# A change to a kernel

A Trainium2 kernel in Tile. Each change is traced through the code before it is run; then its result is given, and at the end why.

## The inputs

From the reference program:

~~~python
D_MODEL = 1024
BATCH = 1
SEQ = 256
DEPTH = 2
RNN_WIDTH = 1024
RNN_BLOCKS = 16
RNN_CONV = 4
LRU_C = 8.0
NSA_HEADS = 16
NSA_KV_HEADS = 4
HEAD_DIM = 64
GQA_REP = NSA_HEADS // NSA_KV_HEADS
CMP_BLOCK = 32
CMP_STRIDE = 16
CMP_HIDDEN = 128
SLC_BLOCK = 64
SLC_TOPK = 4
WINDOW = 256
Q_CHUNK = 64
FORCE_BONUS = 1.0e4
ROPE_THETA = 500000.0
ROPE_DIM = HEAD_DIM // 4
SC_WIDTH = D_MODEL
SC_CONV = 3
D_FF = 2816
FFN_CONV = 3
EPS = 1e-6
NEG = -1e30
AB_SPLITS = (RNN_WIDTH, RNN_WIDTH, NSA_HEADS * HEAD_DIM) + (NSA_KV_HEADS * HEAD_DIM,) * 6 + (3 * NSA_HEADS,)
AB_IN = sum(AB_SPLITS)
AB_MIX = RNN_WIDTH + NSA_HEADS * HEAD_DIM
GRID_W = 64
CTX_LEN = 256
MIX_W = D_MODEL
POOL_W = MIX_W // 2
POOL_GROUPS = 4
POOL_WINDOWS = (2, 4, 8, 16)
POOL_GC = POOL_W // POOL_GROUPS
MLA_HEADS = 8
QK_NOPE = 64
QK_ROPE = 32
V_HEAD = 64
Q_LORA = D_MODEL // 4
KV_LORA = D_MODEL // 4
IN_W = POOL_W + Q_LORA + KV_LORA + QK_ROPE
ROPE_AXIS = QK_ROPE // 2
ROPE_BASE = 10000.0
Q_BLOCK = 128
def setup_inputs(seed=0):
    out = dict(first_inputs(seed))
    for name, value in second_inputs(seed + 1).items():
        if name != "x":
            out[name + "_2"] = value
    return out
def setup_inputs(seed=0):
    import zlib
    import numpy as np
    out = dict(_drawn_inputs(seed))
    spreads = {}
    factors = {'norm_ffn_post': 3.023,
     'lru_b_r': 8.0,
     'lru_b_i': 6.581,
     'cmp_pe_k': 8.0,
     'cmp_pe_v': 7.321,
     'sc_conv_b': 5.784,
     'ffn_conv_b': 3.211,
     'ctx_2': 8.0,
     'c_ctx_2': 8.0,
     'ada_b_2': 3.625,
     'pool_scale_2': 50.67,
     'q_norm_2': 8.0,
     'q_up_2': 8.0,
     'kv_norm_2': 8.0,
     'kv_up_2': 5.479,
     'hy_conv_b_2': 8.0,
     'hy_fb1_2': 6.082,
     'hy_fb2_2': 5.454,
     'hy_fb3_2': 3.773,
     'hy_freq_2': 8.0}
    for name, (base, spread) in spreads.items():
        noise = np.random.default_rng([zlib.crc32(name.encode()), seed]).standard_normal(out[name].shape)
        drawn = base * np.exp(spread * noise) if base else spread * noise
        out[name] = __import__('jax').numpy.asarray(drawn.astype(out[name].dtype))
    for name, factor in factors.items():
        out[name] = (out[name] * factor).astype(out[name].dtype)
    return out
~~~

## The kernel

This version passes the check below. Parts that the changes do not touch are left out, as marked.

~~~python
import math
from contextlib import ExitStack
import numpy as np
import concourse.bass as bass
import concourse.bacc as bacc
import concourse.tile as tile
from concourse import mybir
from concourse.bass_utils import run_bass_kernel_spmd
F32 = mybir.dt.float32
F32R = mybir.dt.float32r
BF16 = mybir.dt.bfloat16
I32 = mybir.dt.int32
AF = mybir.ActivationFunctionType
ALU = mybir.AluOpType
AX = mybir.AxisListType
PSUM = bass.MemoryType.PSUM
T = 256
D = 1024
FF = 2816
SLOT = 2048
RING = 4
# ... lines 22 to 27 stand in the diff
    f = np.float32
    k = {}
    t = np.arange(T)
    inv = (500000.0 ** (-np.arange(8) / 8.0)).astype(f)
    ang = (t.astype(f)[:, None] * inv[None, :]).astype(f).astype(np.float64)
    c = np.ones((128, T)); s = np.zeros((128, T)); rot = np.zeros((128, 128))
    for b in (0, 64):
        for i in range(8):
            c[b + i] = c[b + 8 + i] = np.cos(ang[:, i])
            s[b + i] = s[b + 8 + i] = np.sin(ang[:, i])
            rot[b + 8 + i, b + i] = -1.0
            rot[b + i, b + 8 + i] = 1.0
    k["k_rc"], k["k_rs"], k["k_rot"] = c.astype(f), s.astype(f), rot.astype(f)
    sw = np.zeros((128, 128))
    for i in range(128):
        sw[(i + 64) % 128, i] = 1.0
    k["k_swap"] = sw.astype(f)
    k["k_ident"] = np.eye(128, dtype=f)
    k["k_mask"] = np.where(np.arange(128)[None, :] <= np.arange(128)[:, None], 0.0, NEG).astype(f)
    n = np.arange(15)
    ok = (16 * n + 31)[None, :] <= t[:, None]
    k["k_cmask"] = np.where(ok, 0.0, NEG).astype(f)
    k["k_cone"] = ok.astype(f)
    c = np.ones((96, T)); s = np.zeros((96, T)); rot = np.zeros((96, 96))
    inv = (10000.0 ** (-np.arange(0, 16, 2) / 16.0)).astype(f)
    for ax, pos in ((0, t // 64), (1, t % 64)):
        ang = (pos.astype(f)[:, None] * inv[None, :]).astype(f).astype(np.float64)
# ... lines 55 to 62 left out
    for g, win in enumerate((2, 4, 8, 16)):
# ... lines 64 to 75 left out
    Gr = np.cos(ph.T) * np.where(fr == 0, 1.0, 2.0)[:, None] / 512
    Gi = -np.sin(ph.T) * 2.0 / 512
    Gi[0] = alt / 512
    k["k_four"] = np.concatenate([C, S1, Gr, Gi]).astype(f)
    tt = np.linspace(0.0, 1.0, T, dtype=f)[:, None]
    wa = (f(2.0 * math.pi / T) * t.astype(f))[:, None]
    bands = np.linspace(1e-4, 15, 16, dtype=f)[None, :]
    ba = (bands * wa).astype(f).astype(np.float64)
    k["k_z"] = np.ascontiguousarray(np.concatenate([tt, np.cos(ba), -np.sin(ba)], axis=-1).astype(f).T)
    deltas = np.abs(np.linspace(math.log(1e-2) / 1.5, math.log(1e-2) / 0.3, D, dtype=f))
    dec = np.exp((-tt * deltas[None, :]).astype(f).astype(np.float64))
    r = np.zeros((128, 128 + 128 + 64 + 8))
    r[:, 0:128] = np.arange(128)[None, :]
    r[:, 128:256] = np.arange(128)[:, None] < np.arange(128)[None, :]
    r[:, 256:320] = (np.arange(8)[None, :] < np.arange(8)[:, None]).reshape(1, 64)
    r[:, 320:328] = np.arange(8)[None, :]
    k["k_moe"] = r.astype(f)
    k["k_dec"] = dec.astype(f)
    return k
class Op:
    def __init__(self, f=None, h=None, l=None):
        self.f, self.h, self.l = f, h, l
    def v(self, fn):
        if self.f is not None:
            return Op(f=fn(self.f))
        return Op(h=fn(self.h), l=fn(self.l))
class Unit:
# ... lines 103 to 109 stand in the diff
        nc = self.nc
        P = lambda name, bufs, **kw: ctx.enter_context(tc.tile_pool(name=name, bufs=bufs, **kw))
        self.const = P("const", 1)
        self.resid = P("resid", 2)
# ... lines 114 to 120 stand in the diff
        self.rows = D_("rows", 4)
        self.accp = D_("accp", 2)
        self.t8 = D_("t8", 1)
        self.sm = D_("sm", 2)
        self.vecs = D_("vecs", 4)
# ... lines 126 to 132 stand in the diff
        nc.gpsimd.memset(self.eps6, 1e-6)
        self.eps5 = self.const.tile([128, 1], F32, name="eps5")
        nc.gpsimd.memset(self.eps5, 1e-5)
    def nm(self, s):
        self.n += 1
        return f"{s}{self.n}"
    def dma(self, out, src, eng=None):
        if eng is None:
            self.tc.keep_in_program_order(self.nc.sync.dma_start(out, src))
        else:
            eng.dma_start(out, src)
    def cload(self, name, shape, src=None, pool=None, eng=0):
        t = (pool or self.const).tile(shape, F32, name=self.nm(name))
        self.dma(t, self.a[name] if src is None else src, self.nc.scalar if eng == 0 else eng)
        return t
    def ps(self):
        return self.psp.tile([128, 512], F32, tag="ps", name=self.nm("ps"))
    def tn(self, w):
        return self.tiny.tile([128, w], F32, tag=f"tiny{w}", name=self.nm("tiny"))
    def mm(self, out, L, R, start, stop):
        mm = self.nc.tensor.matmul
        if L.f is not None:
            mm(out, L.f, R.f, start=start, stop=stop)
        else:
            mm(out, L.h, R.h, start=start, stop=False)
            mm(out, L.l, R.h, start=False, stop=False)
            mm(out, L.h, R.l, start=False, stop=stop)
    def split(self, src, shape, pool, tag):
        h, l = (pool.tile([128] + shape, F32R, tag=tag + t, name=self.nm(t)) for t in "hl")
        self.nc.scalar.copy(h, src)
        self.nc.vector.tensor_tensor(l, src, h.bitcast(F32), op=ALU.subtract)
        return Op(h=h, l=l)
    def add(self, units, mods=(), lo=0.08, hi=0.85):
        mods, at = list(mods), 0.0
        total = sum(u.weight for u in mods) or 1.0
        for i, u in enumerate(units):
            while mods and i >= len(units) * (lo + (hi - lo) * (at + mods[0].weight / 2) / total):
                at += mods[0].weight
                self.stream.append(mods.pop(0))
            self.stream.append(u)
        self.stream += mods
    def start(self):
        for i, u in enumerate(self.stream):
            if u.run is not None or not u.pieces:
                self.order.append((u, None, True))
# ... lines 178 to 194 stand in the diff
            for ps, src in u.src:
# ... lines 196 to 204 stand in the diff
            u, p, last = self.order[self.ns]
            if u.v is None:
                return
            if u.run is not None:
                self.mods(1)
                continue
            elif p is not None:
                if self.live >= n:
                    return
                view, shape = p
# ... lines 215 to 227 stand in the diff
        self.ahead()
        while self.order[self.nt][0].run is not None:
            self.nt += 1
        assert self.nt < self.ns
        op = self.order[self.nt][1]
        self.order[self.nt] = None
        self.nt += 1
        return op
    def done(self, n=1, ahead=True):
        self.live -= n
        if ahead:
            self.ahead()
    def pieces(self, n):
        for _ in range(n):
            op = self.take()
            yield op
            self.done()
    def raw(self):
        self.ahead()
# ... lines 247 to 255 stand in the diff
        jp, q = jn // 2, n // 128
        view = {"T": lambda v: v.rearrange("p j (q c) -> p j q c", c=128),
                "N": lambda v: v}[how]
        shape = [jp, n] if how == "N" else [jp, q, 128]
        return [Unit(wv[:, j:j + jn, c0:c0 + n], [jn, n], [(lambda v, b=b: view(v[:, b:b + jp, :]), shape) for b in (0, jp)])
                for j in range(0, 8, jn)]
    def rowu(self, w):
        pc = [(lambda v, i=i: v[:, i, :], [D]) for i in range(2)]
        return [Unit(w[:, i:i + 2, :], [2, D], pc) for i in range(0, w.shape[1], 2)]
    def chunk(self, w, c, vecs, fin, bias=None, mul=None, pool=None):
        nc, wv = self.nc, w.rearrange("(j p) n -> p j n", p=128)
        st = {}
        def run(j0):
            def go(v):
                if j0 == 0:
                    self.flush(keep=1)
                    st["acc"] = [self.accp.tile([128, D], F32, tag="acc", name=self.nm("acc")) for _ in vecs]
                for j in range(2):
                    for s, acc in zip(vecs, st["acc"]):
                        sc = self.col(s)[:, j0 + j:j0 + j + 1]
                        if j0 + j == 0:
                            nc.vector.tensor_scalar(acc, v[:, j, :], sc, None, op0=ALU.mult)
                        else:
                            self.last = nc.vector.scalar_tensor_tensor(acc, v[:, j, :], sc, acc, op0=ALU.mult, op1=ALU.add)
                if j0 == 6:
                    if bias is not None:
                        acc = st["acc"][0]
                        nc.gpsimd.tensor_tensor(acc[0:1, :], acc[0:1, :], st["b"], op=ALU.add)
                    self.fin.append(lambda: fin(*st.pop("acc"), *([st["g"]] if bias is not None else [])))
            return go
        def also():
            st["b"] = self.vecs.tile([128, D], F32, tag="brow", name=self.nm("b"), bufs=1)[0:1]
            self.dma(st["b"], bias)
            st["g"] = (pool or self.rows).tile([128, D], F32, tag="row", name=self.nm("G"))
            if mul is not None:
                self.dma(st["g"], self.bcast(mul))
        return [Unit(wv[:, j:j + 2, c * D:(c + 1) * D], [2, D], run=run(j), weight=len(vecs), also=also if j == 6 and bias is not None else None) for j in range(0, 8, 2)]
    def flush(self, keep=0):
        while len(self.fin) > keep:
            self.fin.pop(0)()
    def acc_cols(self, acc, bias, name, fast=False):
        nc = self.nc
        t = self.const.tile([128, 8], F32, name=self.nm(name))
        if fast:
            ps = self.ps()
# ... lines 301 to 312 left out
    def acc_row(self, acc):
        out = []
        for h in range(2):
            ps = self.ps()
            self.nc.tensor.matmul(ps, self.onesb, acc[:, h * 512:h * 512 + 512], start=True, stop=True)
            out.append((slice(h * 512, h * 512 + 512), ps))
# ... lines 319 to 325 left out
    def params(self, *items, func=None, eng=None):
        n = sum(s.shape[0] for it in items for s in it[1:])
        rows = self.vecs.tile([128, 128], F32, tag="prow", name=self.nm("prow"))[:n]
# ... lines 329 to 335 left out
    def col(self, name):
        group, r, n = self.par[name]
        if "cols" not in group:
# ... lines 339 to 341 left out
            if group["func"] is None:
# ... lines 343 to 355 left out
        acc = self.tn(1)
# ... lines 357 to 362 left out
    def transposed(self, x):
        out = []
        for g in range(2):
# ... lines 366 to 369 left out
            out.append(ps)
        return out
    def affine_hT(self, hT, m, banks, A, B):
        nc = self.nc
        ms = slice(m * 128, m * 128 + 128)
        for g, ps in enumerate(banks):
# ... lines 376 to 386 left out
    def rows_T(self, xs, norm=None, post=None):
        banks = []
        for m in range(2):
            if post:
                post(m)
            banks.append(self.transposed(norm(xs[m]) if norm else xs[m]))
# ... lines 393 to 405 left out
    def defer(self, *steps):
        self.later.append(list(steps))
    def step(self):
        for s in list(self.later):
            s.pop(0)()
            if not s:
                self.later.remove(s)
    def drain(self):
        while self.later:
            self.step()
    def proj_T(self, nq, hT, evac):
        pss = [self.ps() for _ in range(nq // 2)]
        jp = 8 // nq
        for k, op in enumerate(self.pieces(nq)):
# ... lines 420 to 425 left out
        for i, ps in enumerate(pss):
            evac(2 * i, 2, ps)
    def proj_N(self, n, hT, pss, ops=4):
        jp = 8 // ops
        for k, op in enumerate(self.pieces(ops)):
# ... lines 431 to 436 left out
    def out_rows(self, acts, pss, first, last, tail=0):
# ... lines 438 to 442 left out
        for i, w in enumerate(self.pieces(n)):
# ... lines 444 to 499 left out
    def end(self, tail):
# ... lines 501 to 533 left out
    def ffn(self, hT, sp, conv, early=None):
        nc = self.nc
        acc = None
        nb = len(FFB)
        S = [{} for _ in FFB]
        def gate(i):
            c0, cn = FFB[i]
            fn = cn // 128
            gs = sp.tile([128, 4, T], F32, tag="gs", name=self.nm("gs"), bufs=2)
            S[i]["g"] = gs
            if conv is not None:
                w = self.col(f"conv{conv}")
                cw, cb = w[:, :66].rearrange("p (k q) -> p k q", k=3), w[:, 66:88]
            def ev(q0, n, ps):
                if conv is None:
# ... lines 549 to 560 left out
        def up(i):
            fn = FFB[i][1] // 128
            gs = S[i]["g"]
            gh = sp.tile([128, 4, T], F32R, tag="gh", name=self.nm("gh"), bufs=2)
            gl = sp.tile([128, 4, T], F32R, tag="gl", name=self.nm("gl"), bufs=2)
# ... lines 566 to 579 left out
        for i in range(1, nb):
# ... lines 581 to 586 left out
            if acc is None:
# ... lines 588 to 591 left out
        self.flush()
# ... lines 593 to 603 left out
    def mixer_c(self, hT, sp):
# ... lines 605 to 626 left out
        for k, ev in enumerate((ev_cg, ev_v, ev_bg)):
            for h in range(2):
                self.proj_T(4, hT, lambda q0, n, ps: ev(h * 4 + q0, n, ps))
        self.flush()
        self.preload(AF.Sqrt)
        acc = self.acc4()
# ... lines 633 to 656 left out
    def ab_setup(self, sp, lp, lru):
        nc, a = self.nc, self.a
        bd = []
        for n in ("lru_w_r", "lru_w_i"):
            t = lp.tile([128, 8, 128], F32, name=self.nm("bd"))
            nc.gpsimd.memset(t, 0.0)
            bd.append(t)
# ... lines 664 to 673 left out
        def third():
            for i, n in enumerate(("cmp_pe_k", "cmp_pe_v")):
                self.dma(perow[16 * i:16 * i + 16, :], a[n][0].rearrange("(a e) d -> a (e d)", e=2))
            for i, n in enumerate(("cmp_wk2", "cmp_wk2", "cmp_wv2")):
# ... lines 678 to 682 left out
    def lru_params(self, sp):
# ... lines 684 to 686 left out
        ab, e, s, s2, r = (sp.tile([128, 8], F32, name=f"sp{i}") for i in range(5))
        nc.vector.scalar_tensor_tensor(ab, lam, -1.0, lam, op0=ALU.mult, op1=ALU.max)
        nc.scalar.activation(e, ab, AF.Exp, scale=-1.0)
# ... lines 690 to 697 left out
        nc.vector.tensor_scalar(ab, lam, -1.0, 0.0, op0=ALU.mult, op1=ALU.max)
        nc.vector.scalar_tensor_tensor(r, r, 2.0, ab, op0=ALU.mult, op1=ALU.add)
# ... lines 700 to 703 left out
    def mixer_ab(self, hT, sp, lru_stack, lp):
# ... lines 705 to 753 left out
        for h in range(2):
            cs = []
            self.proj_T(4, hT, lambda q0, n, ps: cs.append(conv(4 * h + q0, n, ps)))
            lru(h, cs)
        cst = ExitStack()
        cp = cst.enter_context(tc.tile_pool(name=self.nm("cmp"), bufs=1))
# ... lines 760 to 762 left out
        def compress(which, ps):
            kc2 = self.sm.tile([128, 4, T], F32, tag="xn", name=self.nm("kc2"))
            rw = cp.tile([128, 2, T], F32, tag="rw", name=self.nm("rw"), bufs=2)
            hid = cp.tile([128, 60], F32, tag="hid", name=self.nm("hid"), bufs=2)
# ... lines 767 to 782 left out
            def hidden():
# ... lines 784 to 795 left out
                self.freed()
# ... lines 797 to 807 left out
        self.proj_T(4, hT, lambda q0, n, ps: kv.append(compress(q0 // 2, ps)))
# ... lines 809 to 816 left out
        def kpair(br):
            def ev(q0, n, ps):
                raw = cp.tile([128, 2, T], F32, tag="kraw", name=self.nm("kraw"), bufs=2)
                nc.scalar.copy(raw, pairs(ps, 2))
                def swapped():
                    ps = self.ps()
                    nc.tensor.matmul(pairs(ps, 2), swap, kk[0][:, :, br, :], start=True, stop=True)
                    nc.scalar.copy(kk[1][:, :, br, :], pairs(ps, 2))
                self.defer(lambda: self.rope_T(kk[0][:, :, br, :], raw, rot, C, S, 2, T), swapped)
            return ev
        self.proj_T(2, hT, kpair(0))
        pss = [self.ps(), self.ps()]
        self.proj_N(256, hT, pss, 2)
        self.step()
        for m in range(2):
            nc.scalar.copy(vv[:, m, 0, :], pss[m][:, :256])
        self.proj_T(2, hT, kpair(1))
        pss = [self.ps(), self.ps()]
        self.proj_N(304, hT, pss)
        self.step()
        for m in range(2):
            nc.scalar.copy(vv[:, m, 1, :], pss[m][:, :256])
            nc.scalar.activation(gates[:, m, :], pss[m][:, 256:304], AF.Tanh, scale=0.5)
        nc.vector.tensor_scalar(gates, gates, 0.5, 0.5, op0=ALU.mult, op1=ALU.add)
        def ev_gr(q0, n, ps):
            g = self.sm.tile([128, 512], F32, tag="pn", name=self.nm("g"))
            nc.scalar.activation(g, ps, AF.Gelu_apprx_tanh)
            y = hsc[:, q0:q0 + n, :]
            nc.vector.tensor_tensor(y, y, pairs(g, n), op=ALU.mult)
        for h in range(2):
            self.proj_T(4, hT, lambda q0, n, ps: ev_gr(h * 4 + q0, n, ps))
# ... lines 848 to 854 stand in the diff
        acc = self.acc4()
        acts = self.pair_ops(hsc, 8) + self.pair_ops(oT, 8)
        self.out_rows(acts, acc, True, True, TAIL)
        return acc
    def nsa(self, qT, kk, vv, kcmp, vcmp, gates, rot, C, S):
        nc, a = self.nc, self.a
        with self.tc.tile_pool(name=self.nm("nsa"), bufs=1) as ap:
            oT = self.t8.tile([128, 8, T], F32, tag="hTl", name="oT")
            cm = ap.tile([128, 2, 15], F32, name="cm")
            co = ap.tile([128, 2, 15], F32, name="co")
            nc.scalar.dma_start(cm, a["k_cmask"].rearrange("(m p) n -> p m n", p=128))
            nc.scalar.dma_start(co, a["k_cone"].rearrange("(m p) n -> p m n", p=128))
            mkf = self.sm.tile([128, 128], F32, tag="diag", name="mkf", bufs=1)
            nc.scalar.dma_start(mkf, a["k_mask"])
            mk = ap.tile([128, 2, 128], BF16, name="mk")
            idb = ap.tile([128, 128], BF16, name="idb")
            nc.vector.tensor_copy(mk, mkf[:, None, :].to_broadcast([128, 2, 128]))
            nc.vector.tensor_copy(idb, self.ident)
            pc = ap.tile([128, 2, 16, 15], F32, name="pcmp")
            for m in range(2):
                p = pc[:, m]
                mx, sm = self.tn(16), self.tn(16)
                bc = lambda t: t[:, :, None].to_broadcast([128, 16, 15])
                for s in range(2):
                    hp = slice(s * 64, s * 64 + 64)
                    ps = self.ps()
# ... lines 881 to 899 left out
            P, pT, cT, po = {}, {}, {}, {}
# ... lines 901 to 903 left out
            def scores(n):
                i, s, g, k = where(n)
                hp = slice(s * 64, s * 64 + 64)
                for m in range(2):
# ... lines 908 to 912 left out
                    p = ap.tile([128, 2, kn], F32, tag=f"P{m}", name=self.nm("P"), bufs=2)
# ... lines 914 to 922 left out
                    P[n, m] = p
            def transposes(n):
                i, s, g, _ = where(n)
                pt = [self.ps(), self.ps()]
                for m in range(2):
                    p = P.pop((n, m))
# ... lines 929 to 934 left out
                c = ap.tile([16, 256], F32, tag="cT", name=self.nm("cT"), bufs=1)
# ... lines 936 to 940 left out
            def values(n):
# ... lines 942 to 945 left out
                t, c = pT.pop(n), cT.pop(n)
# ... lines 947 to 951 left out
                if s == 1:
                    nc.vector.tensor_copy(oT[:, i, :], po.pop(i)[:, 0:T])
# ... lines 954 to 963 left out
    def mods2(self, l):
# ... lines 965 to 987 left out
        md["units"] = [self.chunk(w, c, both if c < 2 else ["c_2"], fins[c],
                                  *([brow[:, c, :], None, self.keep if l and c == 5 else None] if c in (2, 5) else [])) for c in range(6)]
# ... lines 990 to 1009 left out
    def mla_units(self):
# ... lines 1011 to 1013 left out
        out.append(Unit(a["k_band"].rearrange("g (m p) n -> p (g m) n", p=128), [8, 256]))
        out.append(Unit(a["pool_w_2"][0].rearrange("g c n -> c g n"), [4, 128]))
        out.append(Unit(a["q_up_2"][0].rearrange("(j p) n -> p j n", p=128), [2, 768]))
# ... lines 1017 to 1067 left out
    def ctx_part(self, cx, md):
        def first():
            self.flush()
# ... lines 1071 to 1075 left out
    def pool_mla(self, hT, sp):
# ... lines 1077 to 1083 left out
        ap = att.enter_context(self.tc.tile_pool(name=self.nm("att"), bufs=1))
# ... lines 1085 to 1125 left out
        sc = 96.0 ** -0.5
        P, pT, po = {}, {}, {}
        def scores(h):
            for m in range(2):
                ps = self.ps()
                nc.tensor.matmul(ps, qT[:, h, m * 128:(m + 1) * 128], kT[:, h, :], start=True, stop=True)
                p = ap.tile([128, 512], F32, tag="P", name=self.nm("P"), bufs=4)
                mx, sm = self.tn(1), self.tn(1)
                nc.vector.tensor_reduce(mx, ps, axis=AX.X, op=ALU.max)
                nc.vector.tensor_scalar(mx, mx, -sc, None, op0=ALU.mult)
                nc.scalar.activation(p, ps, AF.Exp, bias=mx, scale=sc, accum_out=sm)
                nc.vector.reciprocal(sm, sm)
                nc.vector.tensor_scalar(p, p, sm, None, op0=ALU.mult)
                P[h, m] = p
        def transposes(h):
            t = self.sm.tile([128, 4, T], F32, tag="xn", name=self.nm("pT"))
            for m in range(2):
                p, pt = P.pop((h, m)), self.ps()
# ... lines 1144 to 1148 left out
        def values(h):
# ... lines 1150 to 1152 left out
            t = pT.pop(h)
            for kt in range(4):
                nc.tensor.matmul(o, vN[:, kt, h * 64:(h + 1) * 64], t[:, kt, :], start=kt == 0, stop=kt == 3)
            if h % 2:
                nc.scalar.copy(yT[:, 4 + h // 2, :], po.pop(h // 2)[:, :T])
# ... lines 1158 to 1166 left out
        for _ in range(4):
            self.freed()
        att.close()
        self.flush()
        self.preload(AF.Sqrt)
        acc = self.acc4()
# ... lines 1173 to 1184 left out
    def hy_setup(self, sp):
# ... lines 1186 to 1191 left out
        for i, n in enumerate(("hy_fb1_2", "hy_fb2_2", "hy_fb3_2", "hy_freq_2")):
# ... lines 1193 to 1196 left out
        w = self.col("hy")
# ... lines 1198 to 1200 left out
        self.hy = w1, fb, z, cw, cb, sk, alt
    def hyena(self, hT, sp):
        nc, a = self.nc, self.a
        w1, fb, z, cw, cb, sk, alt = self.hy
# ... lines 1205 to 1230 left out
        def layer(i):
# ... lines 1232 to 1234 left out
            y = sp.tile([64, T], F32, tag="fy", name=self.nm("fy"), bufs=2)
# ... lines 1236 to 1243 left out
            hid.append(y)
        hs, K, Y, vn = {}, {}, {}, {}
        def taps(h):
            cs = slice(h * 512, h * 512 + 512)
            hs[h] = [self.sm.tile([128, 2, 512], F32, tag="xn", name=self.nm("hs")) for _ in range(2)]
            for m in range(2):
                s, d = hs[h][0][:, m, :], hs[h][1][:, m, :]
                pss = []
                for k in range(2):
# ... lines 1253 to 1255 left out
                    pss.append(ps)
# ... lines 1257 to 1264 left out
            K[h] = k = sp.tile([128, 5, 512], F32, tag="K", name=self.nm("K"))
# ... lines 1266 to 1332 left out
        acc = self.acc4()
# ... lines 1334 to 1336 left out
        for _ in range(3):
            self.freed()
        self.flush()
        self.preload(AF.Sqrt)
        self.out_rows(acts[4:], acc, False, True, TAIL)
        return acc
    def expert_units(self, wg, wu, wd):
        out = []
        for b in range(7):
            c0 = b * 512
            out.append((self.blk(wg, c0, 512, "N") + self.blk(wu, c0, 512, "N"),
                        self.rowu(wd[c0:c0 + 512, :].rearrange("(i p) n -> p i n", p=128))))
        return out
    def moe_units(self, wg, wu, wd, experts):
        bl = [b for e in experts for b in self.expert_units(wg[e], wu[e], wd[e])]
        out = list(bl[0][0])
        for k in range(1, len(bl)):
            out += bl[k][0] + bl[k - 1][1]
        return out + bl[-1][1]
    def moe(self, xs, md, gb, post):
        nc, a, tc = self.nc, self.a, self.tc
        if post:
            for m in range(2):
                post(m)
            self.end(TAIL)
        self.dense.close()
# ... lines 1363 to 1370 stand in the diff
        below = kc[:, 256:320].rearrange("p (e f) -> p e f", e=8)
        tri = one.tile([128, 128], BF16, name="tri")
        oneb = one.tile([128, 128], BF16, name="oneb")
        nc.vector.tensor_copy(tri, kc[:, 128:256])
        nc.vector.memset(oneb, 1.0)
        rw = one.tile([128, 8, 8], F32, name="rw")
        nc.scalar.dma_start(rw, a["router_w_2"][0].rearrange("(j p) e -> p j e", p=128))
        G = md["G_2"]
        acc = one.tile([128, 2, D], F32, name="acc")
        row = [self.rowb(a[n][1, 0], wk, t, bufs=1) for n, t in (("ln_g_2", "yh"), ("ln_b_2", "yl"))]
        def start(m):
            nc.vector.scalar_tensor_tensor(acc[:, m], xs[m], math.sqrt(2.0), row[0], op0=ALU.mult, op1=ALU.mult)
            nc.vector.scalar_tensor_tensor(acc[:, m], row[1], math.sqrt(2.0), acc[:, m], op0=ALU.mult, op1=ALU.add)
        gate = one.tile([128, 2, 8], F32, name="gate")
        pos = one.tile([128, 2, 8], F32, name="pos")
        selb = one.tile([128, 2, 8], BF16, name="selb")
        uT = [f32(wk, [8, 128], "xh") for _ in range(2)]
        for m in range(2):
            for g, ps in enumerate(self.transposed(xs[m])):
                for i in range(4):
                    j = 4 * g + i
                    o, p = uT[m][:, j, :], ps[:, i * 128:(i + 1) * 128]
                    if i % 2:
                        nc.scalar.activation(o, p, AF.Identity, scale=A[:, j:j + 1], bias=B[:, j:j + 1])
                    else:
                        nc.vector.tensor_scalar(o, p, A[:, j:j + 1], B[:, j:j + 1], op0=ALU.mult, op1=ALU.add)
        for m in range(2):
# ... lines 1398 to 1400 left out
            lg, rk, ex = (one.tile([128, 8], F32, tag=t, name=self.nm(t), bufs=2) for t in ("lg", "rk", "ex"))
            nc.vector.tensor_copy(lg, ps[:, 0:8])
            other, own = lg[:, None, :].to_broadcast([128, 8, 8]), lg[:, :, None].to_broadcast([128, 8, 8])
            gt = f32(one, [8, 8], "gt", bufs=2)
            eq = f32(one, [8, 8], "eq", bufs=2)
# ... lines 1406 to 1433 left out
        def overfull():
# ... lines 1435 to 1438 left out
            gt = f32(one, [8, 8], "gt", bufs=2)
# ... lines 1440 to 1457 left out
        def gather(pcol):
            got = {}
            def first():
                S = f32(wk, [2, 128], "S")
                for m in range(2):
                    nc.vector.tensor_scalar(S[:, m, :], slots, pcol(m), None, op0=ALU.is_equal)
# ... lines 1464 to 1482 left out
        def project(xT):
            ps = self.ps()
            for k, op in enumerate(self.pieces(4)):
# ... lines 1486 to 1501 left out
        def down(op, po, b):
            for i, w in enumerate(self.pieces(4)):
                for h in range(2):
                    self.mm(po[h], op.v(lambda t: t[:, i, :]), w.v(lambda t: t[:, sl(h)]), b == 0 and i == 0, b == 6 and i == 3)
        def scatter(po, st, gcol):
            yh = wk.tile([128, D], F32R, tag="yh", name=self.nm("yh"), bufs=1)
            yl = wk.tile([128, D], F32R, tag="yl", name=self.nm("yl"), bufs=1)
# ... lines 1509 to 1521 left out
        def experts(pcols, gcols):
# ... lines 1523 to 1525 left out
            prev = None
            for e in range(len(pcols)):
                po = None
                nxt = None
                for b in range(7):
                    gs = gate_up(g["xT"])
                    if prev:
                        down(*prev[:3])
                        if prev[2] == 6:
                            self.defer(scatter(prev[1], *prev[3:]))
                    if po is None:
                        po = [self.ps(), self.ps()]
                    prev = (hidden_T(gs), po, b, g["st"], gcols[e])
                    if b == 3 and e + 1 < len(pcols):
                        nxt = gather(pcols[e + 1])
                        self.defer(*nxt[1:])
                if nxt:
                    g = nxt[0]
            down(*prev[:3])
            scatter(prev[1], *prev[3:])()
            self.drain()
        wg, wu, wd = a["moe_gate_2"][0], a["moe_up_2"][0], a["moe_down_2"][0]
        self.defer(overfull, lambda: start(0), lambda: start(1))
        rows = [self.rowb(a[n][1, 1], one, n) for n in ("ln_g_2", "ln_b_2")]
        experts([lambda m, e=e: pos[:, m, e:e + 1] for e in range(8)], [lambda m, e=e: gate[:, m, e:e + 1] for e in range(8)])
        n_over = nc.values_load(eki[0:1, 4:5], min_val=0, max_val=3)
        with tc.For_i(0, n_over, 1):
# ... lines 1553 to 1560 stand in the diff
                nc.vector.tensor_copy(posk[:, k], posk[:, k + 1])
                nc.vector.tensor_copy(gatek[:, k], gatek[:, k + 1])
                nc.vector.tensor_copy(eki[:, k:k + 1], eki[:, k + 1:k + 2])
        for m in range(2):
            x = acc[:, m]
            st = self.tiny.tile([128, 2, 6], F32, tag="bn", name=self.nm("bn"))
            for h in range(2):
                nc.vector.bn_stats(st[:, h, :], x[:, sl(h)])
            self.normalize(x, st)
            for r, op in zip(rows, (ALU.mult, ALU.add)):
                nc.vector.tensor_tensor(x, x, r, op=op)
            nc.sync.dma_start(a["out"][0, m * 128:(m + 1) * 128, :], x)
def body(ctx, tc, a, stages):
    K = Kern(ctx, tc, a)
    nc = tc.nc
    has = lambda *n: any(s in stages for s in n)
    md = [None] * 4
    rows = lambda v: v.rearrange({1: "(r p) -> r p", 2: "k (r p) -> (k r) p", 3: "l k (r p) -> (l k r) p"}[len(v.shape)], p=128)
    if has("ab", "ffn0", "sc", "ffn1"):
        md[0], md[1] = K.mods1(0), K.mods1(1)
    if has("mla", "ffn2", "hy", "moe"):
        md[2], md[3] = K.mods2(0), K.mods2(1)
    def params(n):
        names = set(K.par)
        if n == 0:
            if has("mla", "ffn2", "hy", "moe"):
                K.params(("c_2", rows(a["c_2"])), ("c_ctx", rows(a["c_ctx_2"])), func=AF.Silu)
            if has("ffn0"):
                K.params(("conv0", rows(a["ffn_conv_w"][0]), rows(a["ffn_conv_b"][0])))
            if has("sc"):
                K.params(*[(n, rows(a[n][0])) for n in ("sc_conv_w", "sc_conv_b")])
        else:
            if has("ffn1"):
                K.params(("conv1", rows(a["ffn_conv_w"][1]), rows(a["ffn_conv_b"][1])))
            if has("mla", "ffn2", "hy", "moe"):
                K.params(("ada_b", rows(a["ada_b_2"])), ("ln_g", rows(a["ln_g_2"])))
                K.params(("ln_b", rows(a["ln_b_2"])), *[(n, rows(a[n + "_2"][0])) for n in ("q_norm", "kv_norm", "pool_scale") if has("mla")])
            if has("hy"):
                K.params(("hy", *[rows(a[n][0]) for n in ("hy_conv_w_2", "hy_conv_b_2", "hy_skip_2")]))
        names = [n for n in K.par if n not in names]
        K.defer(lambda: [K.col(n) for n in names])
    if md[0]:
        K.params(("c", rows(a["c"])), func=AF.Silu)
    place = {"ab0": [(0, 0), (0, 1)], "ab": [(0, 2), (0, 3), (0, 4)], "ffn0": [(0, 5), (1, 0), (1, 1), (1, 2), (1, 3)],
             "sc": [(1, 4)], "ffn1": [(2, 0), (2, 1), (1, 5), (2, 2)],
             "mla": [(2, 3), (2, 4)], "ffn2": [(2, 5), (3, 0), (3, 1), (3, 2), (3, 3)], "hy": [(3, 4), (3, 5)], "moe": []}
    uses = {"ab": (0, (0, 1, 2)), "ffn0": (0, (3, 4, 5)), "sc": (1, (0, 1, 2)), "ffn1": (1, (3, 4, 5)), "mla": (2, (0, 1, 2)),
            "ffn2": (2, (3, 4, 5)), "hy": (3, (0, 1, 2)), "moe": (3, (3, 4, 5))}
    need = {(l, c) for s, (l, cs) in uses.items() if s in stages for c in cs}
    first = next(s for s in STAGES if s in stages)
    early, seen = [], False
    for s in ["ab0"] + list(STAGES):
        seen = seen or s == first or (s == "ab0" and first == "ab")
        if not seen:
            early += [c for c in place[s] if c in need]
            place[s] = []
    chunks = lambda cs: [u for l, c in cs if (l, c) in need for u in md[l]["units"][c]]
    K.add([], chunks(early + (place["ab0"] if "ab" in stages else [])))
    ctx_early = "ffn1" in stages and "mla" in stages
# ... lines 1620 to 1625 stand in the diff
        more = []
        if s == "ab":
            u, more = K.ab_units()
        elif s == "ffn0":
            u = K.ffn_units(*ffn(0))
        elif s == "sc":
            u = K.sc_units()
        elif s == "ffn1":
            u = K.ffn_units(*ffn(1), K.ctx_units() if ctx_early else [])
        elif s == "mla":
            u, more = K.mla_units()
        elif s == "ffn2":
            u = K.ffn_units(a["ffn_gate_2"][0], a["ffn_up_2"][0], a["ffn_down_2"][0])
        elif s == "hy":
            u = K.hy_units()
        else:
            u = K.moe_units(a["moe_gate_2"][0], a["moe_up_2"][0], a["moe_down_2"][0], range(8))
        k = len(u) + (16 if s == "ab" else 12 if s == "mla" else 0)
# ... lines 1644 to 1649 stand in the diff
        params(1)
    K.ident = K.cload("k_ident", [128, 128])
    K.preload(AF.Silu)
    xs = []
    for m in range(2):
        x = K.resid.tile([128, D], F32, tag="x", name=f"x0_{m}")
        xs.append(x)
        if "ab" in stages:
            K.at[4 + m] = [lambda m=m: K.dma(xs[m], a["x"][0, m * 128:(m + 1) * 128, :])]
        else:
            nc.scalar.dma_start(x, a["x"][0, m * 128:(m + 1) * 128, :])
    K.start()
    if md[0]:
        K.params(*[(n, rows(a[n])) for n in ("mod_b", "norm_mix_pre", "norm_ffn_pre")], eng=nc.scalar)
        K.col("c")
        K.col("mod_b")
    if "ab" not in stages:
        K.drain()
# ... lines 1668 to 1675 stand in the diff
            p(m)
    def enter(md, A, B, norm=None, gb=None):
        if A not in md or B not in md:
            K.ahead(0)
        banks = K.rows_T(xs, norm, post)
        if post:
            K.flush()
        else:
            with tc.issue_after(K.last.ins):
                K.flush()
        A, B = md[A], md[B]
        if gb:
            A, B = K.fold(gb, A, B)
        hT = K.affine2(banks, A, B)
        if post:
            K.end(TAIL)
        return hT
    def affine(l, k):
        rows = K.ln_rows(l, k)
# ... lines 1695 to 1704 stand in the diff
        K.ahead(0)
# ... lines 1706 to 1724 stand in the diff
        for m in range(2):
            t = K.sm.tile([128, D], F32, tag="xn", name=K.nm("ctx"))
            nc.scalar.dma_start(t, a["ctx_2"][0, m * 128:(m + 1) * 128, :])
            cx.append(t)
# ... lines 1729 to 1741 stand in the diff
        for f in K.ctx_part(cx, md[2]):
# ... lines 1743 to 1770 stand in the diff
        K.flush()
        K.drain()
        K.moe(xs, md[3], gb, post)
        return
    done(post)
    if stages[-1] in ("mla", "ffn2", "hy"):
        l, k = {"mla": (0, 0), "ffn2": (0, 1), "hy": (1, 0)}[stages[-1]]
        K.ln_affine(xs, K.ln_rows(l, k))
    K.dense.close()
    for m in range(2):
        nc.sync.dma_start(a["out"][0, m * 128:(m + 1) * 128, :], xs[m])
INPUTS = [
    "x", "c", "mod_w", "mod_b", "norm_mix_pre", "norm_mix_post", "norm_ffn_pre", "norm_ffn_post", "ab_w_in",
    "ab_conv_w", "ab_conv_b", "lru_w_r", "lru_b_r", "lru_w_i", "lru_b_i", "lru_lam", "cmp_pe_k", "cmp_pe_v",
    "cmp_wk1", "cmp_wk2", "cmp_wv1", "cmp_wv2", "ab_w_out", "sc_w_in", "sc_conv_w", "sc_conv_b", "sc_w_out",
    "ffn_w_gate", "ffn_w_up", "ffn_conv_w", "ffn_conv_b", "ffn_w_down", "c_2", "ctx_2", "c_ctx_2", "ada_w_2",
    "ada_b_2", "ln_g_2", "ln_b_2", "mix_in_w_2", "pool_w_2", "pool_scale_2", "q_norm_2", "q_up_2", "kv_norm_2",
    "kv_up_2", "mix_out_w_2", "ffn_gate_2", "ffn_up_2", "ffn_down_2", "hy_in_w_2", "hy_conv_w_2", "hy_conv_b_2",
    "hy_fw1_2", "hy_fb1_2", "hy_fw2_2", "hy_fb2_2", "hy_fw3_2", "hy_fb3_2", "hy_fout_2", "hy_freq_2", "hy_skip_2",
    "hy_out_w_2", "router_w_2", "moe_gate_2", "moe_up_2", "moe_down_2",
]
STAGES = ("ab", "ffn0", "sc", "ffn1", "mla", "ffn2", "hy", "moe")
def kernel(**inputs):
    nc = bacc.Bacc("TRN2", target_bir_lowering=False, num_devices=1)
    arrays = {n: np.ascontiguousarray(inputs[n]) for n in INPUTS}
    arrays.update(shape_constants())
    a = {n: nc.dram_tensor(n, v.shape, mybir.dt.from_np(v.dtype), kind="ExternalInput").ap() for n, v in arrays.items()}
    a["out"] = nc.dram_tensor("out", (1, T, D), F32, kind="ExternalOutput").ap()
    with tile.TileContext(nc) as tc, ExitStack() as ctx:
        body(ctx, tc, a, STAGES)
    r = run_bass_kernel_spmd(nc, [arrays], core_ids=[0])
    return r.results[0]["out"]
~~~

## The check

Each version is built for the chip and then run in the instruction-level simulator with its race detector on. The run must end, and the outputs must be finite and agree with the reference within bounds. A version can fail by a data race, a semaphore race, a deadlock, NaN or inf, wrong values, a read of memory that it has not written, or a refusal by the build. The simulator fills memory that was never written with NaN and refuses most reads of bytes that still belong to an earlier tile. Tile gives a tile its slot at its first write; tiles of one tag take their slots in the order in which the code first writes them, while other ready work may be reordered; a deadlock over slots is found when the kernel is built. The race detector takes semaphore waits and drains, with what follows from them, as order. Queue order serves between TensorE's matmuls and transposes, except in the row-tile case below; on another engine it does not order a compute instruction's write after an earlier compute instruction's read, whatever the distance. It also counts as data races, when nothing orders them, two engines on one PSUM bank and 32-partition quadrant, reads included; two matmuls from different row tiles of one tiling mode into one bank and quadrant; and two Pool instructions in which different Q7 cores both read or both write the same 16 partitions, the cores being counted from each operand's start partition. A wait on an engine's compute instruction covers its earlier compute instructions. Most reads of SBUF or PSUM bytes last written under another tensor's name are refused, padding included.

## Change 1, to the kernel above

~~~diff
--- before.py
+++ after.py
@@ -22,6 +22,7 @@
 AHEAD = 6
 TAIL = 2
 MRING = 4
+WIDE = {}
 FFB = [(512 * i, 512) for i in range(5)] + [(2560, 256)]
 NEG = -1.0e30
 def shape_constants():
@@ -103,7 +104,7 @@
     def __init__(self, src, shape, pieces=(), run=None, weight=1, also=None):
         self.src = src if isinstance(src, list) else [(slice(0, 128), src)]
         self.shape, self.pieces, self.run, self.weight, self.also = shape, pieces, run, weight, also
-        self.v = None
+        self.v = self.home = None
 class Kern:
     def __init__(self, ctx, tc, a):
         self.ctx, self.tc, self.nc, self.a = ctx, tc, tc.nc, a
@@ -114,7 +115,9 @@
         self.tiny = P("tiny", 4)
         self.psp = P("psp", 8, space=PSUM)
         self.keep = P("keep", 1)
-        self.ring = P("ring", RING)
+        self.ring = P("ring", 1)
+        self.free = [(self.ring, f"u{i}") for i in range(RING)]
+        self.more, self.upto, self.out = [], 0, []
         self.spl = P("spl", AHEAD)
         self.dense = ExitStack()
         D_ = lambda name, bufs: self.dense.enter_context(tc.tile_pool(name=name, bufs=bufs))
@@ -126,7 +129,7 @@
         self.n = 0
         self.stream, self.order, self.fin, self.later, self.par = [], [], [], [], {}
         self.at = {}
-        self.nl = self.nf = self.ns = self.nt = self.live = 0
+        self.nl = self.ns = self.nt = self.live = 0
         self.onesb = self.const.tile([128, 128], F32, name="onesb")
         nc.gpsimd.memset(self.onesb, 1.0)
         self.eps6 = self.const.tile([128, 1], F32, name="eps6")
@@ -178,17 +181,23 @@
             else:
                 self.order += [(u, p, k == len(u.pieces) - 1) for k, p in enumerate(u.pieces)]
         self.load()
-    def slot(self):
-        pool = self.ring if (self.nl - self.base) % self.nring < RING else self.mring
-        return pool.tile([128, SLOT], F32, tag="u", name=self.nm("u"))
+    def widen(self, stack, n, upto):
+        pool = stack.enter_context(self.tc.tile_pool(name=self.nm("wide"), bufs=1))
+        self.more, self.upto = [(pool, f"v{i}") for i in range(n)], upto
+        self.load()
     def load(self):
-        while self.nl < len(self.stream) and self.nl - self.nf < self.nring:
+        while self.nl < len(self.stream):
+            slots = self.more if self.more and self.nl < self.upto else self.free
+            if not slots:
+                return
             for f in self.at.pop(self.nl, ()):
                 f()
             u = self.stream[self.nl]
             if u.also:
                 u.also()
-            t = self.slot()
+            u.home = (slots, slots.pop(0))
+            pool, tag = u.home[1]
+            t = pool.tile([128, SLOT], F32, tag=tag, name=self.nm("u"))
             v = t[:, :math.prod(u.shape)]
             if len(u.shape) == 2:
                 v = v.rearrange("p (a b) -> p a b", a=u.shape[0])
@@ -196,9 +205,9 @@
                 self.dma(v[ps], src)
             u.v = v
             self.nl += 1
-    nring, base = RING, 0
-    def freed(self):
-        self.nf += 1
+    def freed(self, u=None):
+        slots, slot = (u or self.out.pop(0)).home
+        slots.append(slot)
         self.load()
     def ahead(self, n=AHEAD):
         while self.ns < len(self.order):
@@ -215,13 +224,13 @@
                 self.order[self.ns] = (u, self.split(view(u.v), shape, self.spl, "w"), last)
                 self.live += 1
                 if last:
-                    self.freed()
+                    self.freed(u)
             self.ns += 1
     def mods(self, n):
         while n and self.ns < len(self.order) and self.order[self.ns][0].run is not None and self.order[self.ns][0].v is not None:
             u = self.order[self.ns][0]
             u.run(u.v)
-            self.freed()
+            self.freed(u)
             self.ns += 1
             n -= 1
     def take(self):
@@ -247,9 +256,10 @@
         while self.order[self.nt][0].run is not None:
             self.nt += 1
         assert self.nt < self.ns and self.order[self.nt][1] is None
-        v = self.order[self.nt][0].v
+        u = self.order[self.nt][0]
+        self.out.append(u)
         self.nt += 1
-        return v
+        return u.v
     def blk(self, w, c0, n, how="T"):
         wv = w.rearrange("(j p) n -> p j n", p=128)
         jn = 8 if n <= 256 else 4
@@ -848,7 +858,6 @@
         self.drain()
         cst.close()
         lru_stack.close()
-        print('ab cmp closed', tile.free_sbuf_bytes_per_partition(self.tc))
         oT = self.nsa(qT, kk, vv, kcmp, vcmp, gates, rot, C, S)
         self.flush()
         self.preload(AF.Sqrt)
@@ -1363,8 +1372,7 @@
         A, B = self.fold(gb, md["A_2"], md["B_2"])
         P = lambda n, bufs: self.ctx.enter_context(tc.tile_pool(name=n, bufs=bufs, reuse_waits="tile"))
         one, wk = P("mone", 1), P("mwk", 2)
-        self.mring = P("mring", MRING)
-        self.nring, self.base = RING + MRING, self.nl - RING
+        self.widen(self.ctx, MRING, len(self.stream))
         f32 = lambda pool, shape, tag, **kw: pool.tile([128] + shape, F32, tag=tag, name=self.nm(tag), **kw)
         kc = self.cload("k_moe", [128, 328], pool=one)
         slots, eids = kc[:, 0:128], kc[:, 320:328]
@@ -1553,8 +1561,7 @@
             ev = nc.values_load(eki[0:1, 0:1], engines=(mybir.EngineType.SP,), min_val=0, max_val=7)
             dyn = lambda w: [w[bass.ds(ev, 1), :, :].rearrange("o k n -> (o k) n")]
             self.stream = self.moe_units(dyn(wg), dyn(wu), dyn(wd), [0])
-            self.order, self.held, self.nl, self.nf, self.ns, self.nt = [], [], 0, 0, 0, 0
-            self.base = 0
+            self.order, self.nl, self.ns, self.nt, self.upto = [], 0, 0, 0, len(self.stream)
             self.start()
             experts([lambda m: posk[:, 0, m, :]], [lambda m: gatek[:, 0, m, :]])
             for k in range(3):
@@ -1620,6 +1627,7 @@
     if "mla" in stages and not ctx_early:
         K.add(K.ctx_units())
     ffn = lambda i: (a["ffn_w_gate"][i], a["ffn_w_up"][i], a["ffn_w_down"][i])
+    ends = {}
     for s in STAGES:
         if s not in stages:
             continue
@@ -1644,6 +1652,7 @@
         m = chunks(place[s])
         k = round(len(m) * len(u) / k)
         K.add(u, m[:k])
+        ends[s] = max(i for i, v in enumerate(K.stream) if v.run is None) + 1
         K.stream += m[k:] + more
     if "ab" not in stages:
         params(0)
@@ -1668,8 +1677,10 @@
     stack = lambda: ExitStack()
     pool = lambda st, n: st.enter_context(tc.tile_pool(name=n, bufs=1))
     post = None
-    def open_stage():
+    def open_stage(s):
         K.stage = ExitStack()
+        if s in WIDE:
+            K.widen(K.stage, WIDE[s], ends[s])
         return pool(K.stage, K.nm("stage"))
     def done(p):
         for m in range(2):
@@ -1695,10 +1706,9 @@
         K.defer(*[lambda m=m, r=r, op=op: nc.vector.tensor_tensor(xs[m], xs[m], r, op=op)
                   for m in range(2) for r, op in zip(rows, (ALU.mult, ALU.add))])
     if "ab" in stages:
-        sp = open_stage()
+        sp = open_stage("ab")
         lst = stack()
         lp = pool(lst, "lru")
-        print('ab start', tile.free_sbuf_bytes_per_partition(tc))
         hooks = K.ab_setup(sp, lp, [rows(a[n][0]) for n in ("ab_conv_w", "ab_conv_b", "lru_b_r", "lru_b_i", "lru_lam")])
         for i, f in zip((10, 11, 13, 14, 16, 40), hooks + (lambda: params(0), lambda: params(1))):
             K.at[i] = [f]
@@ -1706,19 +1716,19 @@
         hT = enter(md[0], "A_m", "B_m", K.rms)
         acc = K.mixer_ab(hT, sp, lst, lp)
         post = K.post_rms(xs, acc, md[0]["G_m"])
-        print('stage end', tile.free_sbuf_bytes_per_partition(tc)); K.stage.close(); print('closed', tile.free_sbuf_bytes_per_partition(tc))
+        K.stage.close()
     if "ffn0" in stages:
-        sp = open_stage()
+        sp = open_stage("ffn0")
         hT = enter(md[0], "A_f", "B_f", K.rms)
         acc = K.ffn(hT, sp, 0)
         post = K.post_rms(xs, acc, md[0]["G_f"])
-        print('stage end', tile.free_sbuf_bytes_per_partition(tc)); K.stage.close(); print('closed', tile.free_sbuf_bytes_per_partition(tc))
+        K.stage.close()
     if "sc" in stages:
-        sp = open_stage()
+        sp = open_stage("sc")
         hT = enter(md[1], "A_m", "B_m", K.rms)
         acc = K.mixer_c(hT, sp)
         post = K.post_rms(xs, acc, md[1]["G_m"])
-        print('stage end', tile.free_sbuf_bytes_per_partition(tc)); K.stage.close(); print('closed', tile.free_sbuf_bytes_per_partition(tc))
+        K.stage.close()
     mst = stack()
     cx = []
     def context():
@@ -1729,13 +1739,13 @@
     if "mla" in stages:
         K.mla_setup(pool(mst, "mla"))
     if "ffn1" in stages:
-        sp = open_stage()
+        sp = open_stage("ffn1")
         hT = enter(md[1], "A_f", "B_f", K.rms)
         if "mla" in stages:
             context()
         acc = K.ffn(hT, sp, 1, K.ctx_part(cx, md[2]) if "mla" in stages else None)
         post = K.post_rms(xs, acc, md[1]["G_f"])
-        print('stage end', tile.free_sbuf_bytes_per_partition(tc)); K.stage.close(); print('closed', tile.free_sbuf_bytes_per_partition(tc))
+        K.stage.close()
     elif "mla" in stages:
         K.ahead(0)
         context()
@@ -1743,28 +1753,28 @@
             f()
     if "mla" in stages:
         K.drain()
-        sp = open_stage()
+        sp = open_stage("mla")
         hT = enter(md[2], "A_1", "B_1")
         K.k_up(0)
         acc = K.pool_mla(hT, sp)
         post = K.post_ln(xs, acc, md[2]["G_1"])
-        print('stage end', tile.free_sbuf_bytes_per_partition(tc)); K.stage.close(); print('closed', tile.free_sbuf_bytes_per_partition(tc))
+        K.stage.close()
     mst.close()
     if "ffn2" in stages:
-        sp = open_stage()
+        sp = open_stage("ffn2")
         hT = enter(md[2], "A_2", "B_2", None, K.ln_cols(0, 0))
         affine(0, 0)
         acc = K.ffn(hT, sp, None)
         post = K.post_ln(xs, acc, md[2]["G_2"])
-        print('stage end', tile.free_sbuf_bytes_per_partition(tc)); K.stage.close(); print('closed', tile.free_sbuf_bytes_per_partition(tc))
+        K.stage.close()
     if "hy" in stages:
-        sp = open_stage()
+        sp = open_stage("hy")
         K.hy_setup(sp)
         hT = enter(md[3], "A_1", "B_1", None, K.ln_cols(0, 1))
         affine(0, 1)
         acc = K.hyena(hT, sp)
         post = K.post_ln(xs, acc, md[3]["G_1"])
-        print('stage end', tile.free_sbuf_bytes_per_partition(tc)); K.stage.close(); print('closed', tile.free_sbuf_bytes_per_partition(tc))
+        K.stage.close()
     if "moe" in stages:
         gb = K.ln_cols(1, 0)
         K.ahead(0)
~~~

### Trace

1. The hunks, in order.
- `WIDE = {}`: a new empty table.
- `Unit.__init__`: adds `home`.
- `ring`: from `bufs=RING` with one tag "u" to `bufs=1` with tags u0..u3. New lists `free`, `more`, `out`, and `upto`.
- `nf` is removed.
- `slot()` is replaced by `widen()`; `load()` picks a (pool, tag) from a free list.
- `freed(u=None)` returns the unit's slot to its home list.
- `ahead` and `mods` call `freed(u)`.
- `raw()` appends the unit to `self.out`.
- Prints are removed.
- `moe`: `mring` (bufs 4, `reuse_waits="tile"`) is replaced by `widen(self.ctx, MRING, len(self.stream))`, a pool "wide" with tags v0..v3.
- `For_i` body: resets `upto`; drops `held`, `nf`, `base`.
- `ends`, `open_stage(s)`: used only under `if s in WIDE`.

2. Stage widening. `WIDE` is empty, so `K.widen(K.stage, ...)` never runs. `ends[s]` takes `max` over units with `run is None`; every stage adds such units, so the expression has a value.

3. Space. Before: tag "u" with 4 bufs of 2048 × 4 B = 8 KiB, 32 KiB per partition. After: four tags of 8 KiB each, 32 KiB. `mring` was 32 KiB; "wide" with four tags is 32 KiB. The totals match.

4. Dense phase, `more` empty. `slots = self.free`. Units 0..3 take u0, u1, u2, u3; `free` is then empty and `load` returns. `freed(unit 0)` appends u0, and unit 4 takes u0. With frees in stream order this is the old rotation. At most four units are out, as under `nl - nf < 4`. The `self.at` hooks still fire after the capacity test, at the same `nl`.

5. Do out-of-order frees break anything? `raw()` units stay held until a bare `self.freed()`, while `ahead` can free later split units first. Example: raw unit A on u1, split unit B on u2 is freed; the next load takes u2, whose readers (`self.split(view(u.v), ...)`) are traced before `if last: self.freed(u)`. In `mods`, `u.run(u.v)` precedes `self.freed(u)`. The new tile on u2 waits only on traced readers, so no cycle arises from these two calls.

6. Bare `freed()` pops `self.out.pop(0)`, the oldest raw unit. The visible calls: one inside `hidden()` in `compress`, four at the end of `pool_mla`, three in `hyena`. Is the oldest raw unit always the one that is finished?
- `pool_mla`: four frees come together after the attention; the visible raw units in `mla_units` are `k_band`, `pool_w_2`, `q_up_2`, and lines 1017 on are left out. Four frees against a ring of four return everything held at that point.
- `hyena`: three frees come late, ahead of the last `out_rows`.
- `compress`: two calls (`q0 // 2` = 0, 1), each freeing once in `hidden()`.
The `raw()` calls and the order of the `hidden()` calls are left out. Under the old single tag, tiles were first written in code order and the count alone was released; the printed frees follow first-in, first-out use, and nothing printed shows a younger raw unit released before an older one.

7. Does `out` run empty? The old count needed one `freed()` per unit; split and run units free themselves, so each bare call matches a unit without pieces, and those are fetched through `raw()`, which asserts `self.order[self.nt][1] is None` and now records the unit.

8. `self.held` is no longer set in the loop body. The diff of `__init__` shows no `held`, so dense stages ran without it; no printed line reads it.

9. MoE, main part. At `widen`, `ahead(0)` has run and up to four MoE units sit on u-tags. `more` = v0..v3, `upto = len(self.stream)`. `load` takes v0..v3 for the next four units. Then `self.more` is empty and falsy, so `slots = self.free`. A freed u-slot is used at once; a freed v-slot goes back to the same list object (`u.home[0]`) and is preferred. Eight units are in flight in steady state, as with `nring = 8`. Each unit count: per block 2 gate + 2 up (`jn = 4`) + 2 down units = 6, × 7 blocks × 8 experts = 336 units. All have pieces, so each is freed in stream order inside `ahead`.

10. End of the main stream. The last `take` asserts `nt < ns`, so every piece has been split and every unit freed. `free` holds four u-tags, `more` four v-tags, in some rotated order. No ring tile is live across the loop entry.

11. `For_i` body. 42 units, `upto = 42`. `start()` calls `load()`: units 0..3 take the v-tags, units 4..7 the u-tags. Unit 0 is freed, unit 8 takes its v-tag; a middle unit such as 20 takes whichever slot was just returned; unit 41 is last, and all eight slots are returned. The body is traced once, so every trip uses the same addresses, and each tile is written by its DMA before the split reads it. Both pools were used inside the loop before as well as outside it, and each tile's life lies wholly inside the body.

12. The removed `reuse_waits="tile"`. The "wide" pool opens after `self.dense.close()`, on bytes that earlier, closed pools held. The first DMA into v0 must follow the last readers of those bytes. Is that wait lost? The pool is opened through `tc.tile_pool` with the default setting, the same way as `open_stage` pools, `nsa`'s `ap` after `cst.close()`, and `att`; Tile releases each earlier tile after all its accessors and hands out space from what is released. The option names the granularity of the reuse wait. `one` and `wk` keep it. The pool order `one`, `wk`, wide is unchanged, so addresses match `mring`.

13. Can a coarser wait deadlock? The four v-loads are now traced inside `widen`, on the sync queue under `keep_in_program_order`; formerly they came at the next `load`. They wait on readers traced before `self.dense.close()`, which in turn need only earlier DMAs. `kc` and `rw` load on the scalar queue. One later use remains: `self.col` in left-out lines could read `vecs` rows after the close, but `K.drain()` and `self.fold` precede `widen` in unchanged order. No cycle appears.

14. Reads under a stale name. Each load writes `v[ps]` of the new tile, and the readers use the same `u.v`. Shapes and views are unchanged, so no byte is read that the tile's own DMA did not write, beyond what the views covered already. No engine, operand or PSUM use changes.

15. Weighing. No fault is certain. The riskiest new access is the DMA into a tag returned by a bare `freed()`; it is closed by `slots, slot = (u or self.out.pop(0)).home` together with first-in, first-out frees placed after the readers, and a mismatch in left-out lines could show as a build deadlock. Second is the first write to the "wide" pool, ordered by Tile's release of the earlier tiles. The forecast is a pass.

Verdict before the run: it passes the check (chance of passing: 82 in 100).

### Result

The version deadlocked.

~~~text
DeadlockException: Deadlock detected!
Tile acc1115_6959 (needed by I-6961, InstTensorScalarPtr from kernel.py::287) is waiting for a slot of tag 'acc' of pool 'accp' (bufs=2); all of that tag's slots are held by acc1042_6397, acc1043_6398.
Tile u1117_6965 (needed by I-6966, InstDMACopy from kernel.py::144) is waiting for a slot of tag 'u2' of pool 'ring' (bufs=1); all of that tag's slots are held by u1092_6818.
If the tiles on a line above must be live at the same time, raise bufs= for their tag or give some of them another tag.
  line 1809, in kernel: with tile.TileContext(nc) as tc, ExitStack() as ctx:
~~~

## Trying a fix

I-6961, a `tensor_scalar` in `chunk`, needs acc1115; both `accp` slots belong to acc1042 and acc1043, whose final readers wait in `self.fin` because of `flush(keep=1)`. By the numbering, I-6961 likely reads u1092, and `freed(u)` then loads u1117 at once. Step 5 stopped at traced readers, but such a reader can itself wait for later-traced work. Giving each slot its own tag, with `bufs=1`, binds u1117 to u2 behind u1092. In-order sync DMAs stop there, and the weights needed before the deferred fin likely lie behind them. Previously, u1117 could take any released slot of "u". A repair can keep list capacity without naming a physical slot. Sharing a tag does this without more space for `accp`. `widen` has the same slip.

~~~diff
--- before.py
+++ after.py
@@ -116,6 +116,6 @@
         self.psp = P("psp", 8, space=PSUM)
         self.keep = P("keep", 1)
-        self.ring = P("ring", 1)
-        self.free = [(self.ring, f"u{i}") for i in range(RING)]
+        self.ring = P("ring", RING)
+        self.free = [(self.ring, "u")] * RING
         self.more, self.upto, self.out = [], 0, []
         self.spl = P("spl", AHEAD)
@@ -183,6 +183,6 @@
         self.load()
     def widen(self, stack, n, upto):
-        pool = stack.enter_context(self.tc.tile_pool(name=self.nm("wide"), bufs=1))
-        self.more, self.upto = [(pool, f"v{i}") for i in range(n)], upto
+        pool = stack.enter_context(self.tc.tile_pool(name=self.nm("wide"), bufs=n))
+        self.more, self.upto = [(pool, "v")] * n, upto
         self.load()
     def load(self):
~~~

The lists now hold interchangeable permits, and u1117 may take any of the four ring slots once its last reader is done. Until `widen`, the number of units out and the order of loads equal the old ones, so the delayed acc reader holds one slot only. Space stays at 32 KiB for each pool. What remains is the mixture-of-experts part, unreached so far: earlier loads in `widen`, a wide pool without `reuse_waits="tile"`, and v-slots first in the loop. No cycle shows there. Chance of passing: 85 in 100.

The patched version passed the check.

The pass confirms that, with shared tags and the same counts, the build finds no cycle over slots; the patched version was not run on a chip. It cures the fault and keeps the free lists, each unit's `home` and `widen`, but gives up the fixed slot per unit. The `widen` hunk was not tested alone. The try's weights needed before the `fin` are a guess at left-out lines. The try's one slot for the delayed reader is too low a count for the whole chunk: its later units add into the same `acc` tiles, so they can hold ring slots as well. Four shared slots are no guarantee by themselves; the pass shows that they suffice in this stream.

## Why change 1 failed

The deciding rule comes from the check's description and the message: a tile waits for a slot of its own tag. `keep=1` also stands in the passing kernel. There, tag "u" had four slots, so loads could go round the stuck one until the `fin` ran.

No kernel is built.

On a chip. The build stops while the instructions are being ordered, so no program exists and nothing reaches a chip.

The trace in hindsight. Step 5 went wrong: "The new tile on u2 waits only on traced readers, so no cycle arises". It assumed that a traced reader can run. The reader in `go` also writes a new `acc` tile and needs a slot for it.

No step visited `chunk`. The printed `D_("accp", 2)`, `for _ in vecs`, `both if c < 2`, `self.flush(keep=1)` and the order `(2, 0), (2, 1)` in `place` point to two two-vector chunks in a row (the definition of `both` is left out). That asks for four `acc` tiles on two slots, with the release traced later.

Step 4 is also false: "this is the old rotation". The old tag "u" gave a tile any of four slots at its first write, whereas the change fixed one slot at trace time. The patched version restores that slack.

Step 15 ranked the bare `freed()` first, while the failing path likely ran through `freed(u)` in `mods`. Steps 12 and 13 accepted the removal of `reuse_waits="tile"`; the patched version passed without it. The counts 32 KiB, 336 and 42 hold.

To carry over. When one tag with several bufs is split into single-slot tags chosen at trace time, check for each slot whether a reader of it can stall on a slot of another tag whose release is traced later, and whether that release in turn needs work queued behind the blocked load. Only both together close a cycle of this kind. Count the live tiles of that other tag against its bufs, deferred finishers included.
